# A change to a kernel

A Trainium2 kernel in raw Bass. Each change is traced through the code before it is run; then its result is given, and at the end why.

## The inputs

From the reference program:

~~~python
D_MODEL = 2048
BATCH = 1
SEQ = 256
DEPTH = 1
N_MEM = 256
D_MIX = 2 * D_MODEL
D_SSD = D_MIX // 2
D_SC = D_MIX - D_SSD
SSD_HEADDIM = 64
SSD_HEADS = D_SSD // SSD_HEADDIM
SSD_GROUPS = 4
SSD_STATE = 128
SSD_CONV = 4
SSD_CHUNK = 256
D_XBC = D_SSD + 2 * SSD_GROUPS * SSD_STATE
DT_MIN = 1e-3
DT_MAX = 1e-1
SC_CONV = 3
SC_GROUPS = 16
XA_HEADS = 4
XA_HEADDIM = 128
D_XA = XA_HEADS * XA_HEADDIM
D_FF = ((8 * D_MODEL + 3 * 256 - 1) // (3 * 256)) * 256
NORM_EPS = 1e-5
D_IN_PROJ = D_SSD + D_XBC + SSD_HEADS + 3 * D_SC
IN_SPLITS = [D_SSD,
             D_SSD + D_XBC,
             D_SSD + D_XBC + SSD_HEADS,
             D_SSD + D_XBC + SSD_HEADS + D_SC,
             D_SSD + D_XBC + SSD_HEADS + 2 * D_SC]
D_MIX_2 = D_MODEL
D_POOL = D_MIX_2 // 4
D_HYENA = 3 * D_MIX_2 // 8
D_GMLP = D_MIX_2 - D_POOL - D_HYENA
POOL_WINDOWS = (2, 4, 8, 16)
N_POOL_GROUPS = len(POOL_WINDOWS)
POOL_GROUP_DIM = D_POOL // N_POOL_GROUPS
HYENA_GROUP_DIM = 128
CHUNK = 128
def setup_inputs(seed=0):
    out = dict(first_inputs(seed))
    for name, value in second_inputs(seed + 1).items():
        if name != "x":
            out[name + "_2"] = value
    return out
def setup_inputs(seed=0):
    import zlib
    import numpy as np
    out = dict(_drawn_inputs(seed))
    spreads = {}
    factors = {'ssd_conv_b': 3.171,
     'd_skip': 6.956,
     'ssd_norm': 4.543,
     'sc_norm': 4.616,
     'mem_norm': 8.0,
     'norm_xa': 8.0,
     'norm_ffn': 4.46,
     'pool_b_2': 6.734,
     'hy_short_b_2': 8.0,
     'hy_filt_freq1_2': 8.0,
     'hy_filt_freq2_2': 23.059,
     'gm_ln_g_2': 3.082,
     'gm_ln_b_2': 8.0,
     'ffn_conv_b_2': 5.179,
     'norm_ffn_2': 3.046}
    for name, (base, spread) in spreads.items():
        noise = np.random.default_rng([zlib.crc32(name.encode()), seed]).standard_normal(out[name].shape)
        drawn = base * np.exp(spread * noise) if base else spread * noise
        out[name] = __import__('jax').numpy.asarray(drawn.astype(out[name].dtype))
    for name, factor in factors.items():
        out[name] = (out[name] * factor).astype(out[name].dtype)
    return out
~~~

## The kernel

This version passes the check below. Parts that the changes do not touch are left out, as marked.

~~~python
from collections import deque
import concourse.bass as bass
from concourse import mybir
F32 = mybir.dt.float32
F32R = mybir.dt.float32r
ALU = mybir.AluOpType
ACT = mybir.ActivationFunctionType
AX = mybir.AxisListType
L = 256
D = 2048
KT = 16
FT = 44
# ... lines 13 to 16 left out
NW = 4
# ... lines 18 to 43 left out
A_ATT = dict(kT=0, v=1024)
# ... lines 45 to 51 left out
class Queue:
    def __init__(self, name, sem):
        self.name, self.sem, self.n, self.items = name, sem, 0, []
    def add(self, fn, waits, inc):
        tok = None
# ... lines 57 to 59 left out
        self.items.append((flat(waits), fn, inc))
# ... lines 61 to 82 left out
        self.ap, self.free = ap, []
# ... lines 84 to 86 left out
    def take(self):
        assert self.slots, "no buffer left"
        return self.slots.popleft()
    def give(self, slot, *toks):
        slot.free = flat(toks)
        self.slots.append(slot)
def program(nc, T_):
    sems = []
    def sem(name):
        g = nc.semaphore(name)
        s = g.__enter__()
        sems.append(g)
# ... lines 99 to 126 left out
    def act(fn, *w):
        return q["act"].add(fn, w, True)
    def dve(fn, *w):
        return q["dve"].add(fn, w, True)
    def pool(fn, *w):
        return q["pool"].add(fn, w, True)
# ... lines 133 to 139 left out
    def done():
        return [(x.sem, x.n) for x in q.values() if x.n and x.name != "sp"]
    def P(name, i=0, n=1, p=128):
        return par[0:p, POFF[name] + i:POFF[name] + i + n]
    def a_(off, n, p=128):
        return A[0:p, off:off + n]
    TR = Ring([Tt[:, i * 256:(i + 1) * 256] for i in range(NT)])
# ... lines 147 to 155 left out
    def load_mem(i):
        dma("sp", s_mem[i], memT[:, i * 1024:(i + 1) * 1024], T_["memT"][:, i * 1024:(i + 1) * 1024])
# ... lines 158 to 160 left out
        s.free = [t_pad]
    dve(lambda e: e.tensor_tensor(gg[:, :], P("norm_final", 0, 16), P("norm_mix_2", 0, 16), ALU.mult), t_par)
    def load_x(i):
        dma("sp", s_x[i], hT[:, i * 1024:(i + 1) * 1024], T_["xT"][:, i * 1024:(i + 1) * 1024])
    h = [[None] for _ in range(KT)]
    def hk(k):
        return hT[:, k * 256:(k + 1) * 256]
    def rsqrt(v, y, u, t, vfree=None):
        t1 = act(lambda e: e.activation(u, v, ACT.Sqrt), t, vfree)
        yield
        t2 = dve(lambda e: e.reciprocal(y, u), t1, vfree)
        t3 = dve(lambda e: e.tensor_tensor(u, y, y, ALU.mult), t2)
        t4 = dve(lambda e: e.scalar_tensor_tensor(u, u, -0.5, v, ALU.mult, ALU.mult), t3)
        return dve(lambda e: e.scalar_tensor_tensor(y, u, 1.5, y, ALU.add, ALU.mult), t4)
    def split(items):
        out = []
        for X, k, src, tok, free, *g in items:
            hi = X[:, k * 512:k * 512 + 256]
            sc = g[0] if g else 1.0
            out.append([act(lambda e, hi=hi, src=src, sc=sc: e.activation(hi, src, ACT.Copy, scale=sc), tok, free,
                            t_par if g else None)])
        yield
        for n, (X, k, src, tok, free, *g) in enumerate(items):
# ... lines 184 to 188 left out
            out[n].append(dve(fn, out[n][0], tok, free))
        return out
    root_tok = [None]
    class Norm:
        def __init__(self, n):
            self.n, self.i, self.bank, self.acc, self.atok = n, 0, AUX.take(), None, None
        def pair(self, srcs, scales=(1.0, 1.0)):
            ss = []
            for (src, tok), sc in zip(srcs, scales):
                s = TR.take()
                ss.append((s, act(lambda e, s=s, src=src, sc=sc: e.activation(s.ap, src, ACT.Square, scale=sc), tok, s.free)))
# ... lines 200 to 202 left out
            (s0, t0), (s1, t1) = ss
            if i == self.n - 2:
                root_tok[0] = act(lambda e: e.activation(root[:, :], ones[:, 0:1], ACT.Sqrt), t_ones, root_tok[0])
            if i < self.n - 1:
                t = pool(lambda e: e.tensor_tensor(s0.ap, s0.ap, s1.ap, ALU.add), t0, t1)
# ... lines 208 to 215 left out
            t = dve(lambda e: e.tensor_tensor(s0.ap, s0.ap, s1.ap, ALU.add), t0, t1)
            TR.give(s1, t)
            ps, acc = self.bank.ap[:, 0:256], self.acc
            yield
            t1 = pe(lambda e: e.matmul(ps, ones[:, :], acc.ap, start=True, stop=False), self.atok, t_ones, self.bank.free)
            yield
            self.tok = pe(lambda e: e.matmul(ps, ones[:, :], s0.ap, start=False, stop=True), t)
            TR.give(acc, t1)
            TR.give(s0, self.tok)
        def finish(self, n, eps, keep, kfree=None):
            assert self.i == self.n
            v, u = TR.take(), TR.take()
            ps = self.bank.ap[:, 0:256]
            t = dve(lambda e: e.tensor_scalar(v.ap, ps, 1.0 / n, eps, ALU.mult, ALU.add), self.tok, v.free)
            AUX.give(self.bank, t)
            t = yield from rsqrt(v.ap, keep, u.ap, t, [u.free, kfree])
            TR.give(v, t)
# ... lines 233 to 255 stand in the diff
        for i, g in enumerate(groups):
            units.append(dict(src=W[col, g], g=g, kn=kn, w=w, X=X, post=post if i == n - 1 else None,
                              start=i == 0, stop=i == n - 1, mode=mode, col=col, pre=pre if i == 0 else None))
    s_raw = [sem(f"d_raw{i}") for i in range(NRAW)]
    raw_free = [[] for _ in range(NRAW)]
    w_free = [[] for _ in range(NW)]
# ... lines 262 to 266 left out
    def split_unit(i):
        s, r = i % NW, i % NRAW
        src, hi, lo = raw[:, r * UN:(r + 1) * UN], wh[:, s * UN:(s + 1) * UN], wl[:, s * UN:(s + 1) * UN]
        t1 = act(lambda e: e.activation(hi, src, ACT.Copy), raw_tok[i], w_free[s])
        t2 = dve(lambda e: e.tensor_tensor(lo, src, hi.bitcast(F32), ALU.subtract), t1, w_free[s])
        raw_free[r] = [t1, t2]
        split_tok[i] = [t1, t2]
# ... lines 274 to 276 left out
        before = None
# ... lines 278 to 289 left out
    def advance():
        for c in list(chains):
            if c[2] or c not in chains:
                continue
            c[2] = True
            try:
                next(c[1])
                c[2] = False
            except StopIteration:
                chains.remove(c)
    def finish_chains(name=None):
        while any(name is None or c[0] == name for c in chains):
# ... lines 302 to 307 left out
    def chain(name, gen):
        c = [name, gen, True]
        chains.append(c)
        try:
            next(gen)
            c[2] = False
        except StopIteration:
            chains.remove(c)
    def drain(name=None):
        while any(name is None or c[0] == name for c in tasks):
# ... lines 318 to 322 left out
    def run():
        pair = [0]
        dma("sp", s_par, par[:, :], T_["par"])
# ... lines 326 to 328 left out
        dma("sp", s_id, ident[:, :], T_["ident"])
        start()
        n_split = 0
        for i, u in enumerate(units):
            while n_split < min(2 * i + 1, i + 1 + SPLIT_AHEAD, len(units)):
# ... lines 334 to 341 left out
            if u["pre"]:
                u["pre"]()
            s, w, kn = i % NW, u["w"], u["kn"]
            p = pair[0] % 2
            nb = 2 if w == 256 else 1
            while u["start"] and not all(bank_free[p]):
                advance()
            for kk in range(kn):
                k = u["g"] * kn + kk
                x, xt = u["X"](k)
                for c in range(nb):
                    bank = banks[2 * p + c]
                    st, sp = u["start"] and kk == 0, u["stop"] and kk == kn - 1
                    last = c == nb - 1 and kk == kn - 1
                    wt = [split_tok[i] if kk == 0 and c == 0 else None, xt, bank_free[p][c] if st else None]
                    b0 = s * UN + kk * w
                    if u["mode"] == "A":
                        W1, W2 = wh[:, b0 + 128 * c:b0 + 128 * c + 128], wl[:, b0 + 128 * c:b0 + 128 * c + 128]
                        pe(lambda e, bank=bank, W1=W1, x=x, st=st: e.matmul(bank[:, :], W1, x, start=st, stop=False),
                           *wt, inc=False)
                        t = pe(lambda e, bank=bank, W2=W2, x=x, sp=sp: e.matmul(bank[:, 0:256], W2, x[:, 0:256],
                                                                               start=False, stop=sp), inc=last)
                    else:
                        W1, W2 = wh[:, b0:b0 + 256], wl[:, b0:b0 + 256]
                        xh, xl = x[:, c * 128:c * 128 + 128], x[:, 256 + c * 128:384 + c * 128]
                        for m, (l, r) in enumerate([(xh, W1), (xh, W2), (xl, W1)]):
                            t = pe(lambda e, bank=bank, l=l, r=r, st=st, sp=sp, m=m: e.matmul(
                                bank[:, 0:256], l, r, start=st and m == 0, stop=sp and m == 2),
                                *wt, inc=last and m == 2)
            w_free[s] = [t]
            if u["post"]:
                fr = [[] for _ in range(nb)]
                chain(u["post"].__name__, u["post"]([u["col"] * nb + c for c in range(nb)],
# ... lines 375 to 378 left out
            advance()
            step()
    def X1k(k):
        while x1tok[k] is None:
            advance()
        return X1[:, k * 512:(k + 1) * 512], x1tok[k]
    def XGk(k):
        while xgtok[k % 16] is None:
            advance()
            step()
        return XG[:, (k % 16) * 512:(k % 16 + 1) * 512], xgtok[k % 16]
    x1tok, xgtok = [None] * 16, [None] * 16
    x1free = [[]]
    kT = lambda i: a_(A_ATT["kT"] + 256 * i, 256)
    vv = lambda mt: a_(A_ATT["v"] + 512 * mt, 512)
    kT_tok, v_tok = [None] * 4, []
    scale_buf = [RS[:, 0:256], RS[:, 256:512]]
    scale_n = [0]
    def new_scale():
        scale_n[0] += 1
# ... lines 399 to 412 stand in the diff
            toks[k + i] = out[i]
    def input_norm(src, tok, gain, X, toks, key):
        n = Norm(8)
        for k in range(0, 16 + LAG, 2):
# ... lines 417 to 422 left out
        res[key] = (ap, t, i)
    res = {}
    def use_scale(key):
        rs_now["key"] = key
    memc = a_(A_MEM + 4096, 2)
    def fast(gen, n):
        i = 0
        for _ in gen:
            i += 1
            if i % n == 0:
                yield
    def mem_task():
# ... lines 435 to 440 stand in the diff
                   tok, bk.free, t_id)
        yield
        t = act(lambda e: e.activation(memc, bk.ap[:, 0:256:128], ACT.Copy), t)
        AUX.give(bk, t)
        tm["memc"] = t
        scale_last[i] = scale_last[i] + [t]
    def start_x():
# ... lines 448 to 457 stand in the diff
    def post_v(cts, bks, tok, frs):
        col = cts[0] // 2
        while "memc" not in tm:
            yield
        for mt in range(2):
            t = act(lambda e, mt=mt: e.activation(vv(mt)[:, col * 256:(col + 1) * 256], bks[mt][:, 0:256], ACT.Copy,
                                                  scale=memc[:, mt:mt + 1]), tok, tm["memc"])
            v_tok.append(t)
            frs[mt].append(t)
        yield
    tm = {}
    for c in range(2):
        proj(T_["w_k"], c, range(4), XGk, post_k)
    for c in range(2):
        proj(T_["w_v"], c, range(4), XGk, post_v, mode="B")
# ... lines 473 to 476 left out
    def conv(items, ntap, off, wname, nch, bname=None):
        ts = []
        for src, out, wi, stok, ofree in items:
            b = P(bname, wi) if bname else 0.0
            ts.append(act(lambda e, src=src, out=out, wi=wi, b=b: e.activation(
                out, src[:, off:off + 256], ACT.Identity, scale=P(wname, wi), bias=b), stok, ofree, t_par))
        yield
        for k in range(1, ntap):
            for n, (src, out, wi, stok, ofree) in enumerate(items):
                ts[n] = dve(lambda e, k=k, src=src, out=out, wi=wi: e.scalar_tensor_tensor(
                    out, src[:, off + k:off + k + 256], P(wname, k * nch + wi), out, ALU.mult, ALU.add), ts[n], stok)
        return ts
    am = A_MIX
    Uo, Co, Vo = ([a_(am[n] + 256 * i, 256) for i in range(2)] for n in "UCV")
# ... lines 491 to 503 stand in the diff
                         ts[i], u_tok[i], rr[i].free)
            TR.give(ss[i], ts[i])
        ufree[0] = list(ts)
        yield
        j = cts[0] - 32
        ts = yield from conv([(rr[i].ap, Co[i], j + i, ts[i], cfree[0]) for i in range(2)], 3, 1, "sc_w", 16)
        c_tok[:] = ts
# ... lines 511 to 521 stand in the diff
            TR.give(ss[i], ts[i])
        cfree[0] = list(ts)
        yield
        V, sq, v, u, y = (a_(am[n], 512) for n in ("V", "sq", "n0", "n1", "n2"))
        t = act(lambda e: e.activation(sq, V, ACT.Square), ts, scfree[0])
# ... lines 527 to 534 left out
        tt = [dve(lambda e, i=i: e.scalar_tensor_tensor(Vo[i], Vo[i], P("sc_norm", j + i), y[:, 256 * i:256 * i + 256],
                                                        ALU.mult, ALU.mult), t) for i in range(2)]
        scfree[0] = tt
        out = yield from split([(XG, j + i, Vo[i], tt[i], xgfree[0]) for i in range(2)])
        vfree[0] = out
        for i in range(2):
            xgtok[j + i] = out[i]
    scfree = [None]
    xgfree = [[]]
    def begin_sc():
        begin_mix()
        xgfree[0] = done()
# ... lines 547 to 570 stand in the diff
        t4 = act(lambda e: e.activation(b1, x, ACT.Abs), t3)
        t5 = act(lambda e: e.activation(b1, b1, ACT.Exp, scale=-1.0), t4)
        t14 = act(lambda e: e.activation(al[:, 0:1], P("a_log", p=32), ACT.Exp), t_par)
        yield
# ... lines 575 to 591 left out
        for n, (src, tk) in enumerate([(acs, t17), (b4, t13)]):
# ... lines 593 to 596 left out
        yield
        t = act(lambda e: e.activation(dcol, bk.ap[:, 0:128], ACT.Copy), t)
        AUX.give(bk, t)
        tm["dt"] = t
# ... lines 601 to 610 stand in the diff
            yield
            for i in range(2):
                RR.give(rr[i], ts[i])
                out, ofree = dstf(i0 + i)
                t2 = act(lambda e, i=i, out=out: e.activation(out, ss[i].ap, ACT.Silu), ts[i], ofree)
                TR.give(ss[i], t2)
                tm[("xbc", i0 + i)] = t2
                if i0 + i >= 20:
                    tasks.append(["cb", cb_task(i0 + i - 20), 0])
        return post
    def bc_dst(i):
        o = am["BT"] + 256 * (i - 16)
        return a_(o, 256), None
    def cb_task(g):
# ... lines 625 to 628 left out
        B, C = a_(am["BT"] + 256 * g, 256), a_(am["CT"] + 256 * g, 256)
# ... lines 630 to 633 left out
        t = dve(lambda e: e.tensor_tensor(a_(am["cbm"] + 384 * g, 384), bk.ap[:, 0:384], mask, ALU.mult), t, tm["mask"])
        AUX.give(bk, t)
        tm[("cb", g)] = t
    xsfree, zsfree = [[] for _ in range(8)], [[] for _ in range(8)]
    def XS(j):
        return a_(am["XS"] + 256 * (j % 8), 256)
# ... lines 640 to 648 stand in the diff
            tasks.append([f"ssd{j // 4}", ssd_task(j), 0])
    dfree, mfree, xfree = [None, None], [None, None], [None, None]
    gacc = {}
    def ssd_task(j):
# ... lines 653 to 655 left out
        for st in range(2):
            t1 = pe(lambda e, st=st: e.transpose(tb.ap[:, 128 * st:128 * st + 128], xs[:, 128 * st:128 * st + 128], ident[:, :]),
                    xt, tb.free, t_id)
        for hh in range(2):
            t2 = pe(lambda e, hh=hh: e.matmul(bb.ap[:, 256 * hh:256 * hh + 256],
# ... lines 661 to 663 left out
        xdt = a_(am["xdt"][q_], 256)
        for st in range(2):
# ... lines 666 to 669 left out
            t3 = dve(lambda e, o=o, i0=i0, i1=i1: e.tensor_tensor(o, i0, i1, ALU.mult), t1, tm["dt"], xfree[q_])
        Dd, M = a_(am["D"][q_], 768), a_(am["M"][q_], 768)
        for hh in range(2):
            for st in range(2):
# ... lines 674 to 676 left out
                t4 = act(lambda e, o=o, i0=i0, sc=sc: e.activation(o, i0, ACT.Relu, scale=-1.0, bias=sc),
                         t2, tm["dt"], dfree[q_])
        AUX.give(bb, t4)
        t5 = act(lambda e: e.activation(Dd, Dd, ACT.Exp, scale=-1.0), t4)
        yield
        cb = a_(am["cbm"] + 384 * g, 384)
# ... lines 683 to 699 left out
        t8 = dve(lambda e: e.scalar_tensor_tensor(xs, xs, P("d_skip", j), yo, ALU.mult, ALU.add), t7, t1, t_par)
        AUX.give(tb, t8)
        yield
        t9 = pool(lambda e: e.tensor_tensor(xs, xs, ZS(j), ALU.mult), t8, tm[("z", j)])
        zsfree[j % 8] = [t9]
# ... lines 705 to 708 left out
        while j % 4 and gacc.get("n") != j:
# ... lines 710 to 717 left out
        if j % 4 == 3:
            chain(f"norm{g}", ssd_norm_task(g, gacc["s"], gacc["t"]))
    def ssd_norm_task(g, acc, t):
# ... lines 721 to 724 left out
        v, rs = TR.take(), TR.take()
        t = dve(lambda e: e.tensor_scalar(v.ap, bk.ap[:, 0:256], 1.0 / 512, 1e-5, ALU.mult, ALU.add), t, v.free)
        AUX.give(bk, t)
        rt = yield from rsqrt(v.ap, rs.ap, acc.ap, t, rs.free)
# ... lines 729 to 735 stand in the diff
                  for i in (n0, n0 + 1)]
            out = yield from split([(XG, n0 + i, XS(n0 + i), ts[i], xgfree[0]) for i in range(2)])
            for i in range(2):
                xgtok[n0 + i] = out[i]
                xsfree[(n0 + i) % 8] = out[i]
        TR.give(rs, ts)
    def xs_dst(i):
        drain(f"ssd{i // 4 - 2}")
        finish_chains(f"norm{i // 4 - 2}")
        return XS(i), xsfree[i % 8]
# ... lines 746 to 757 stand in the diff
                if k == 0:
                    cur[0] = Norm(8)
                    x1free[0] = done()
                src, tk = [hk(k), hk(k + 1)], h[k:k + 2]
                if k == 0:
                    x1tok[:] = [None] * 16 if gains else x1tok
                    if key == "fin":
                        cur2[0] = Norm(8)
                if gains:
                    yield from gained(k, src, tk, gains, X1, x1tok, x1free[0])
                yield from cur[0].pair(list(zip(src, tk)))
                if key == "fin":
                    yield from cur2[0].pair(list(zip(src, tk)), [P("norm_final", k), P("norm_final", k + 1)])
                if key == "out":
                    for i in range(2):
                        h[k + i] = act(lambda e, i=i: e.activation(hk(k + i), hk(k + i), ACT.Copy, scale=P("norm_final_2", k + i)),
                                       h[k + i])
                if k == 14:
                    while cur[0].i < 8 or (key == "fin" and cur2[0].i < 8):
                        yield
                    ap, si, fr = new_scale()
                    rt = yield from cur[0].finish(D, eps, ap, fr)
                    if key == "fin":
                        yield from second_norm("norm_final", ap, rt)
                    else:
                        res[key] = (ap, rt, si)
        return post
    def second_norm(gain, r1, rt):
        bank, n2 = cur2[0].bank, cur2[0]
        v, u, y = TR.take(), TR.take(), TR.take()
        t = dve(lambda e: e.scalar_tensor_tensor(v.ap, bank.ap[:, 0:256], 1.0 / D, r1, ALU.mult, ALU.mult), n2.tok, rt, v.free)
        AUX.give(bank, t)
# ... lines 790 to 796 left out
        res["fin"] = (ap, t, si)
        yield
        yield
        for k in range(16):
            h[k] = dve(lambda e, k=k: e.scalar_tensor_tensor(hk(k), hk(k), P(gain, k), r1, ALU.mult, ALU.mult), rt, h[k], x1tok[k])
            if k % 2 == 1:
                yield
        scale_last[1 - si] = h[15]
# ... lines 805 to 844 stand in the diff
    def att_task(hd, t):
        yield
        qT = a_(ax["qT"] + 256 * hd, 256)
        sb = AUX.take()
        for st in range(2):
            t = pe(lambda e, st=st: e.matmul(sb.ap[:, 256 * st:256 * st + 256], qT[:, 128 * st:128 * st + 128], kT(hd),
                                             start=True, stop=True), t, kT_tok[hd], sb.free)
        yield
        Pp, PT = a_(ax["P"] + 512 * hd, 512), a_(ax["PT"] + 512 * hd, 512)
        st_ = a_(ax["st"] + 16 * hd, 16)
        tt = []
        for st in range(2):
            mx, nb, sm, ri = (st_[:, 8 * st + i:8 * st + i + 1] for i in range(4))
            src = sb.ap[:, 256 * st:256 * st + 256]
            o = Pp[:, 256 * st:256 * st + 256]
            ta = dve(lambda e, mx=mx, src=src: e.tensor_reduce(mx, src, AX.X, ALU.max), t, pfree[0])
            tb = dve(lambda e, nb=nb, mx=mx: e.tensor_scalar(nb, mx, -SC, None, ALU.mult), ta)
            tt.append((tb, nb, sm, ri, src, o))
        tq = []
        for tb, nb, sm, ri, src, o in tt:
            tc = act(lambda e, nb=nb, sm=sm, src=src, o=o: e.activation(o, src, ACT.Exp, bias=nb, scale=SC, accum_out=sm),
                     tb, ta)
            td = dve(lambda e, sm=sm, ri=ri: e.reciprocal(ri, sm), tc)
            tq.append(dve(lambda e, o=o, ri=ri: e.tensor_scalar(o, o, ri, None, ALU.mult), td))
# ... lines 869 to 877 left out
        t = act(lambda e: e.activation(PT, pb.ap[:, :], ACT.Copy), t)
# ... lines 879 to 886 left out
        t = act(lambda e: e.activation(s.ap, ob.ap[:, 0:256], ACT.Copy), t, s.free)
        AUX.give(ob, t)
        [xgtok[hd]] = yield from split([(XG, hd, s.ap, t, xgfree[0])])
        TR.give(s, xgtok[hd])
    def pre_q():
        begin("xa")
        pfree[0] = done()
        xgfree[0] = pfree[0]
        xgtok[:] = [None] * 16
    for c in range(2):
        proj(T_["w_q"], c, range(4), X1k, post_q, pre=pre_q if c == 0 else None)
    for c in range(8):
        proj(T_["w_o"], c, [0], XGk, residual((lambda k: P("norm_ffn", k), "ffn", 1e-5)))
# ... lines 900 to 910 left out
    def filter_task(fr):
        F, G, dec, w3, hf = (a_(af[n], w) for n, w in (("F", 1024), ("G", 1024), ("dec", 1536), ("w3", 1536), ("hf", 3072)))
        feat, w1, w2 = a_(af["feat"], 256, 33), a_(af["w1"], 64, 33), a_(af["w2"], 64, 64)
        z, kk, z2 = (a_(af["s"] + 256 * i, 256, 64) for i in range(3))
        K = a_(af["K"], 3840).rearrange("p (m c) -> p m c", m=5)
        dma("sp", s_f1, feat, T_["feat"], fr)
        dma("sp", s_f1, w1, T_["f_w1"], fr)
        dma("sp", s_f1, w2, T_["f_w2"], fr)
        t_f1 = dma("sp", s_f1, w3[0:64, :], T_["f_w3"], fr)
        dma("sp", s_fil, F, T_["dftF"], fr)
        dma("sp", s_fil, G, T_["dftG"], fr)
        t_fil = dma("sp", s_fil, dec, T_["decay"], fr)
        for _ in range(8):
            yield
        bk = AUX.take()
        t = pe(lambda e: e.matmul(bk.ap[0:64, 0:256], w1, feat, start=True, stop=True), t_f1, bk.free)
        yield
        t = dve(lambda e: e.tensor_scalar(z, bk.ap[0:64, 0:256], P("f_b1", p=64), P("f_fr1", p=64), ALU.add, ALU.mult), t, t_par)
# ... lines 929 to 939 stand in the diff
        for st in range(2):
            for c in range(4):
                bk = AUX.take()
                t = pe(lambda e, st=st, c=c, bk=bk: e.matmul(bk.ap[:, 0:384], z2[:, 128 * st:128 * st + 128],
# ... lines 944 to 950 left out
                thf.append(t)
                yield
        tk = {}
        for m in range(4):
            for c in range(2):
# ... lines 956 to 965 left out
                tk[m, c] = act(lambda e, m=m, c=c, bk=bk: e.activation(K[:, m, 384 * c:384 * c + 384], bk.ap[:, 0:384], ACT.Copy), t)
# ... lines 967 to 975 left out
    slot_free = [[] for _ in range(16)]
    SG = [None, None]
    def pre_ffn():
        begin("ffn")
        fr = done()
        for i in range(16):
# ... lines 982 to 990 stand in the diff
            SG[i] = ss[i]
    def product(cts, ss, ts, gate):
        gg = list(SG)
        for i in range(2):
# ... lines 995 to 997 left out
        k = cts[0]
        out = yield from split([(XG, (k + i) % 16, ss[i].ap, ts[i], slot_free[(k + i) % 16]) for i in range(2)])
        for i in range(2):
            xgtok[(k + i) % 16] = out[i]
# ... lines 1002 to 1010 stand in the diff
        def p(cts, bks, tok, frs):
            if cts[1] == 15:
                for k in kts:
                    slot_free[k % 16] = [tok]
# ... lines 1015 to 1017 left out
    def ready(kts):
        def f():
            while not all(k in made for k in kts):
                advance()
        return f
    def ffn(Wg, Wu, Wd, pg, pu, pre, norm):
        chunks = [list(range(8 * c, 8 * c + 8)) for c in range(4)] + [list(range(32, 36)), list(range(36, 44))]
        nextc = 0
        for p in range(FT // 2):
            proj(Wg, p, range(4), X1k, pg, pre=pre if p == 0 else None)
            proj(Wu, p, range(4), X1k, pu)
            done_t = 2 * p
            while nextc < 4 and chunks[nextc][-1] < done_t:
                kts = chunks[nextc]
                for c in range(8):
                    proj(Wd, c, [k // 4 for k in kts[::4]], XGk, after_down(kts, residual()),
                         pre=ready(kts) if c == 0 else None)
                nextc += 1
        kts = chunks[4]
        for c in range(8):
            proj(Wd, c, [8], XGk, after_down(kts, residual()), pre=ready(kts) if c == 0 else None)
        kts = chunks[5]
        for c in range(8):
            proj(Wd, c, [k // 4 for k in kts[::4]], XGk, after_down(kts, residual(norm)), pre=ready(kts) if c == 0 else None)
    ffn(T_["w_gate"], T_["w_up"], T_["w_down"], post_gate, post_up, pre_ffn,
# ... lines 1043 to 1046 left out
    def pre_b2():
        drain_tasks()
        begin("fin")
        fr = done()
        for dst, name in ((a_(ab["IF"], 1024), "dftI"), (a_(ab["ws"], 768), "gm_ws"), (a_(ab["bs"], 768), "gm_bs"),
                          (a_(ab["wp"], 512), "pool_w"), (g_(gb["gain"], 1536), "gm_gb")):
            tm["b2"] = dma("sp", s_b2, dst, T_[name], fr)
        tm["b2free"] = fr
        xgtok[:] = [None] * 16
# ... lines 1056 to 1064 stand in the diff
            RR.give(r, t)
        return ts
    zT = lambda e: a_(ab["z"] + 256 * e, 256)
    ztoks = [None] * 6
# ... lines 1069 to 1073 left out
    def post_hx1(cts, bks, tok, frs):
        e0 = cts[0] - 10
        ss = [TR.take() for _ in "ab"]
        ts = yield from cconv(bks, tok, frs, [(s.ap, s.free) for s in ss], [6 + e0, 7 + e0], "hy_w", "hy_b", 18)
# ... lines 1078 to 1080 left out
        if e0 == 4:
            tasks.append(["hyena", hyena_task(), 0])
    def post_hx0(cts, bks, tok, frs):
        e0 = cts[0] - 4
        x0toks[e0:e0 + 2] = yield from cconv(bks, tok, frs, [(a_(ab["x0"] + 256 * (e0 + i), 256), tm["b2free"]) for i in range(2)],
                                             [e0, e0 + 1], "hy_w", "hy_b", 18)
    def transposes(src, toks, dst, fr):
        out = []
        for st in range(2):
            for c in range(2):
# ... lines 1091 to 1098 left out
                t = act(lambda e, o=o, bk=bk: e.activation(o, bk.ap[:, 0:384], ACT.Copy), t, fr)
                AUX.give(bk, t)
                out.append(t)
        tm["tr"] = out
    def hyena_task():
        K = a_(ab["K"], 3840).rearrange("p (m c) -> p m c", m=5)
        F, IF = a_(ab["F"], 1024), a_(ab["IF"], 1024)
# ... lines 1106 to 1113 left out
        for hf in range(2):
            sl = slice(384 * hf, 384 * hf + 384)
            tf = []
            for m in range(4):
# ... lines 1118 to 1124 left out
                t = act(lambda e, m=m, bk=bk: e.activation(zf[:, m, :], bk.ap[:, 0:384], ACT.Copy), t, zfree)
                AUX.give(bk, t)
                tf.append(t)
# ... lines 1128 to 1130 left out
            for m in range(2):
# ... lines 1132 to 1134 left out
                t1 = dve(lambda e, zr=zr, kr=kr: e.tensor_tensor(ta, zr, kr, ALU.mult), *w)
                t2 = pool(lambda e, zi=zi, ki=ki: e.tensor_tensor(tb, zi, ki, ALU.mult), *w)
                t3 = dve(lambda e, zr=zr, ki=ki: e.tensor_tensor(tc, zr, ki, ALU.mult), *w)
                t4 = pool(lambda e, zi=zi, k2=k2: e.tensor_tensor(zi, zi, k2, ALU.mult), t2, *w)
                yield
                t5 = dve(lambda e, zr=zr: e.tensor_tensor(zr, ta, tb, ALU.subtract), t1, t2, t3)
# ... lines 1141 to 1146 left out
            for i in range(3):
# ... lines 1148 to 1153 left out
                zfree.append(t)
                yield
                t = dve(lambda e, e_=e_, bk=bk: e.scalar_tensor_tensor(zT(e_), zT(e_), P("hy_skip", e_), bk.ap[:, 0:256],
# ... lines 1157 to 1160 left out
    def hyena_out():
        while "zf_done" not in tm:
            yield
        for e0 in (0, 2, 4):
            items = []
            for e_ in (e0, e0 + 1):
                x0 = a_(ab["x0"] + 256 * e_, 256)
                t = dve(lambda e, e_=e_, x0=x0: e.tensor_tensor(x0, x0, zT(e_), ALU.mult), ztoks[e_], x0toks[e_])
                items.append((XG, 4 + e_, x0, t, [tm["zt_done"], tm["zf_done"]]))
            out = yield from split(items)
            xgtok[4 + e0:6 + e0] = out
            yield
# ... lines 1173 to 1182 stand in the diff
            TR.give(ss[i], vgtok[e0 + i])
        if e0 == 4:
            tasks.append(["gmlp", gmlp_task(), 0])
    def gmlp_task():
        vt = g_(gb["vt"], 1536)
        gain, bias = g_(gb["gain"], 768), g_(gb["gain"] + 768, 768)
        ws, bs = a_(ab["ws"], 768), a_(ab["bs"], 768)
# ... lines 1190 to 1193 left out
        for st in range(2):
# ... lines 1195 to 1197 left out
            rr, u, y = (sm.ap[:, 32 * st + 14 + i:32 * st + 15 + i] for i in range(3))
# ... lines 1199 to 1201 left out
            t1 = dve(lambda e, mv=mv, rr=rr: e.tensor_scalar(rr, mv[:, 1:2], 1e-5, None, ALU.add), t)
            t2 = act(lambda e, u=u, rr=rr: e.activation(u, rr, ACT.Sqrt), t1)
            yield
            t2 = dve(lambda e, u=u, y=y: e.reciprocal(y, u), t2)
            t3 = dve(lambda e, u=u, y=y: e.tensor_tensor(u, y, y, ALU.mult), t2)
            t3 = dve(lambda e, u=u, rr=rr: e.scalar_tensor_tensor(u, u, -0.5, rr, ALU.mult, ALU.mult), t3)
# ... lines 1208 to 1212 left out
            tv.append(t6)
# ... lines 1214 to 1216 left out
        for _ in range(3):
# ... lines 1218 to 1232 left out
    def pool_task(g, s, t0, pfr):
        half = 2 ** g
        w = 2 * half
        ce = a_(ab["rc"], 280)
# ... lines 1237 to 1241 left out
        t1 = dve(lambda e: e.tensor_tensor(d.ap[:, 0:8], d.ap[:, 0:8], P("rcnt", 16 * g, 8), ALU.mult), tc)
        t2 = dve(lambda e: e.tensor_tensor(d.ap[:, 248:256], d.ap[:, 248:256], P("rcnt", 16 * g + 8, 8), ALU.mult), tc)
        t3 = dve(lambda e: e.scalar_tensor_tensor(d.ap, d.ap, 1.0 / w, s.ap, ALU.mult, ALU.subtract), t1, t2)
# ... lines 1245 to 1250 left out
        t = pe(lambda e: e.matmul(bk.ap[:, 0:256], a_(ab["wp"] + 128 * g, 128), d.ap, start=True, stop=True), t3, tm["b2"], bk.free)
        yield
        t = dve(lambda e: e.tensor_scalar(d.ap, bk.ap[:, 0:256], P("pool_b", g), P("pool_scale", g), ALU.add, ALU.mult), t)
        AUX.give(bk, t)
        while "gain_done" not in tm:
            yield
        [xgtok[g]] = yield from split([(XG, g, d.ap, t, tm["gain_done"])])
        TR.give(d, xgtok[g])
# ... lines 1259 to 1267 stand in the diff
            tasks.append(["hout", hyena_out(), 0])
        for ct, s, t in zip(cts, ss, ts):
            tasks.append(["pool", pool_task_late(ct, s, t), 0])
        yield
# ... lines 1272 to 1281 stand in the diff
        drain("gmlp")
        ts = [dve(lambda e, i=i: e.tensor_tensor(ss[i].ap, ss[i].ap, vg(e0 + i), ALU.mult), ts[i], vgtok[e0 + i]) for i in range(2)]
        out = yield from split([(XG, 10 + e0 + i, ss[i].ap, ts[i], [tm["vt_done"], tm["zf_done"]]) for i in range(2)])
        for i in range(2):
            xgtok[10 + e0 + i] = out[i]
            TR.give(ss[i], out[i])
    W2 = T_["w_in_2"]
    first = True
    for base, n, post in ((8, 3, post_hv), (5, 3, post_hx1), (14, 3, post_gv), (2, 3, post_hx0), (0, 2, post_pool), (11, 3, post_gu)):
        for c in range(n):
# ... lines 1292 to 1298 stand in the diff
        fr = done()
        for i in range(16):
            slot_free[i] = fr
    def post_gate2(cts, bks, tok, frs):
        ss = [TR.take() for _ in "ab"]
        ts = yield from cconv(bks, tok, frs, [(s.ap, s.free) for s in ss], cts, "fc_w", "fc_b", 88)
# ... lines 1305 to 1308 left out
    def post_val2(cts, bks, tok, frs):
        ss = [TR.take() for _ in "ab"]
        ts = yield from cconv(bks, tok, frs, [(s.ap, s.free) for s in ss], [FT + c for c in cts], "fc_w", "fc_b", 88)
        yield
        yield from product(cts, ss, ts, dve)
    ffn(T_["w_gate_2"], T_["w_val_2"], T_["w_down_2"], post_gate2, post_val2, pre_ffn2,
# ... lines 1315 to 1317 left out
    rs_ap, rt, _ = res["out"]
    s_out = [sem(f"d_out{i}") for i in range(4)]
    outs = []
    for i, eng in ((3, pool), (0, dve), (1, dve), (2, dve)):
        o = hT[:, i * 1024:(i + 1) * 1024]
        o3 = o.rearrange("p (k t) -> p k t", k=4)
        t = eng(lambda e, o3=o3: e.tensor_tensor(o3, o3, rs_ap.unsqueeze(1).to_broadcast([128, 4, 256]), ALU.mult),
                rt, h[4 * i:4 * i + 4])
        outs.append(dma("sp", s_out[i], T_["out"][:, i * 1024:(i + 1) * 1024], o, t))
    with nc.Block() as block:
        @block.sync
        def _(eng):
            for waits, fn, _ in q["sp"].items:
# ... lines 1331 to 1336 left out
        def _(eng):
            q["pe"].play(eng)
        @block.vector
        def _(eng):
            q["dve"].play(eng)
        @block.scalar
        def _(eng):
            q["act"].play(eng)
        @block.gpsimd
        def _(eng):
# ... lines 1347 to 1352 left out
def kernel(**inputs):
# ... lines 1354 to 1358 left out
    I = {k: np.asarray(v) for k, v in inputs.items()}
# ... lines 1360 to 1397 left out
    P = {
# ... lines 1399 to 1444 left out
    T_ = {k: nc.dram_tensor(f"in_{k}", v.shape, mybir.dt.from_np(v.dtype), kind="ExternalInput").ap() for k, v in arr.items()}
    T_["out"] = nc.dram_tensor("out_0", (128, 4096), F32, kind="ExternalOutput").ap()
# ... lines 1447 to 1450 left out
~~~

## The check

Each version is built for the chip and then run in the instruction-level simulator with its race detector on. The run must end, and the outputs must be finite and agree with the reference within bounds. A version can fail by a data race, a semaphore race, a deadlock, NaN or inf, wrong values, a read of memory that it has not written, or a refusal by the build. The simulator fills memory that was never written with NaN and refuses most reads of bytes that still belong to an earlier tile.

## Change 1, to the kernel above

~~~diff
--- before.py
+++ after.py
@@ -233,23 +233,25 @@
             TR.give(u, t)
             return t
     rs_now = {}
-    def evac(pairs, tok, frees, scaled=True):
+    def evac(pairs, tok, frees):
+        key = rs_now["key"]
         ts = []
         for (bank, out, ofree), fr in zip(pairs, frees):
             tmp = TR.take()
             ts.append((tmp, act(lambda e, tmp=tmp, bank=bank: e.activation(tmp.ap, bank[:, 256:512], ACT.Copy), tok, tmp.free)))
-        res = []
+        out_t = []
         for (bank, out, ofree), fr, (tmp, t) in zip(pairs, frees, ts):
             t = dve(lambda e, tmp=tmp, bank=bank, out=out: e.tensor_tensor(out, bank[:, 0:256], tmp.ap, ALU.add), t, ofree)
             TR.give(tmp, t)
             fr.append(t)
-            res.append(t)
-        if scaled:
-            rs, rt, ri = scale()
-            for n, (bank, out, ofree) in enumerate(pairs):
-                res[n] = dve(lambda e, out=out: e.tensor_tensor(out, out, rs, ALU.mult), res[n], rt)
-            scale_last[ri] = res
-        return res
+            out_t.append(t)
+        while key not in res:
+            yield
+        rs, rt, ri = res[key]
+        for n, (bank, out, ofree) in enumerate(pairs):
+            out_t[n] = dve(lambda e, out=out: e.tensor_tensor(out, out, rs, ALU.mult), out_t[n], rt)
+        scale_last[ri] = out_t
+        return out_t
     units = []
     def proj(W, col, groups, X, post, w=256, kn=UK, mode="A", pre=None):
         n = len(groups)
@@ -399,14 +401,6 @@
         i = scale_n[0] % 2
         return scale_buf[i], i, scale_last[i]
     scale_last = [[], []]
-    def scale_ready():
-        key = rs_now["key"]
-        while key not in res:
-            yield
-    def scale():
-        while rs_now["key"] not in res:
-            advance()
-        return res[rs_now["key"]]
     def gained(k, src, tok, gain, X, toks, free):
         out = yield from split([(X, k + i, src[i], tok[i], free, gain(k + i)) for i in range(2)])
         for i in range(2):
@@ -435,6 +429,8 @@
         yield from input_norm(lambda k: memT[:, k * 256:(k + 1) * 256], t_mem, lambda k: P("mem_norm", k), XG, xgtok, "mem")
         ap, tok, i = res["mem"]
         yield
+        yield
+        yield
         bk = AUX.take()
         for st in range(2):
             t = pe(lambda e, st=st: e.transpose(bk.ap[:, 128 * st:128 * st + 128], ap[:, 128 * st:128 * st + 128], ident[:, :]),
@@ -448,10 +444,9 @@
         chain("n1", fast(input_norm(hk, t_x, lambda k: P("norm_mix", k), X1, x1tok, "x"), 2))
     def start():
         use_scale("mem")
-        chain("mem", fast(mem_task(), 3))
+        chain("mem", fast(mem_task(), 2))
     def post_k(cts, bks, tok, frs):
-        yield from scale_ready()
-        r = evac([(b, kT(ct), None) for ct, b in zip(cts, bks)], tok, frs)
+        r = yield from evac([(b, kT(ct), None) for ct, b in zip(cts, bks)], tok, frs)
         for ct, t in zip(cts, r):
             kT_tok[ct] = t
         yield
@@ -491,13 +486,11 @@
     cfree, vfree, ufree = [None], [None], [None]
     u_tok, c_tok = [None, None], [None, None]
     def post_u(cts, bks, tok, frs):
-        yield from scale_ready()
-        u_tok[:] = evac([(b, Uo[i], ufree[0]) for i, b in enumerate(bks)], tok, frs)
+        u_tok[:] = yield from evac([(b, Uo[i], ufree[0]) for i, b in enumerate(bks)], tok, frs)
         yield
     def post_c(cts, bks, tok, frs):
-        yield from scale_ready()
         ss, rr = [TR.take() for _ in "ab"], [RR.take() for _ in "ab"]
-        ts = evac([(b, s.ap, s.free) for b, s in zip(bks, ss)], tok, frs)
+        ts = yield from evac([(b, s.ap, s.free) for b, s in zip(bks, ss)], tok, frs)
         yield
         for i in range(2):
             ts[i] = pool(lambda e, i=i: e.tensor_tensor(rr[i].ap[:, 3:259], ss[i].ap, Uo[i], ALU.mult),
@@ -511,11 +504,10 @@
         for r, t in zip(rr, ts):
             RR.give(r, t)
     def post_b(cts, bks, tok, frs):
-        yield from scale_ready()
         j = cts[0] - 16
         finish_chains("post_c")
         ss = [TR.take() for _ in "ab"]
-        ts = evac([(b, s.ap, s.free) for b, s in zip(bks, ss)], tok, frs)
+        ts = yield from evac([(b, s.ap, s.free) for b, s in zip(bks, ss)], tok, frs)
         yield
         for i in range(2):
             ts[i] = pool(lambda e, i=i: e.tensor_tensor(Vo[i], ss[i].ap, Co[i], ALU.mult), ts[i], c_tok[i], vfree[0])
@@ -547,24 +539,22 @@
         scfree[0] = xgfree[0]
         ufree[0] = xgfree[0]
         xgtok[:] = [None] * 16
-    for j in range(8):
-        proj(T_["w_sc"], j, range(4), X1k, post_u, pre=begin_sc if j == 0 else None)
-        proj(T_["w_sc"], 16 + j, range(4), X1k, post_c)
-        proj(T_["w_sc"], 8 + j, range(4), X1k, post_b)
     mask = a_(am["mask"], 384)
     s_mask = sem("d_mask")
     dtb = [a_(am["dtb"] + 256 * i, 256, 32) for i in range(8)]
     dcol = a_(am["dcol"], 128)
     acs = dtb[7]
     def post_dt(cts, bks, tok, frs):
-        yield from scale_ready()
         bank, fr = bks[0], frs[0]
         ps = [bank[0:32, 0:256], bank[0:32, 256:512]]
         x, b1, b2, b3, b4, al, b6 = dtb[:7]
         t1 = act(lambda e: e.activation(b1, ps[1], ACT.Copy), tok)
         t2 = dve(lambda e: e.tensor_tensor(x, ps[0], b1, ALU.add), t1)
         fr.append(t2)
-        rs, rt, _ = scale()
+        key = rs_now["key"]
+        while key not in res:
+            yield
+        rs, rt, _ = res[key]
         t2 = dve(lambda e: e.tensor_tensor(x, x, rs[0:32, :], ALU.mult), t2, rt)
         t3 = dve(lambda e: e.tensor_scalar(x, x, P("dt_bias", p=32), None, ALU.add), t2, t_par)
         yield
@@ -601,10 +591,9 @@
         tm["acs"] = t17
     def post_xbc(dstf):
         def post(cts, bks, tok, frs):
-            yield from scale_ready()
             i0 = cts[0] - 16
             rr = [RR.take() for _ in "ab"]
-            ts = evac([(b, r.ap[:, 3:259], r.free) for b, r in zip(bks, rr)], tok, frs)
+            ts = yield from evac([(b, r.ap[:, 3:259], r.free) for b, r in zip(bks, rr)], tok, frs)
             yield
             ss = [TR.take() for _ in "ab"]
             ts = yield from conv([(rr[i].ap, ss[i].ap, i0 + i, ts[i], ss[i].free) for i in range(2)], 4, 0, "conv_w", 24, "conv_b")
@@ -640,9 +629,8 @@
     def ZS(j):
         return a_(am["ZS"] + 256 * (j % 8), 256)
     def post_z(cts, bks, tok, frs):
-        yield from scale_ready()
         drain(f"ssd{cts[0] // 4 - 2}")
-        r = evac([(b, ZS(j), zsfree[j % 8]) for j, b in zip(cts, bks)], tok, frs)
+        r = yield from evac([(b, ZS(j), zsfree[j % 8]) for j, b in zip(cts, bks)], tok, frs)
         yield
         for j, t in zip(cts, r):
             tm[("z", j)] = act(lambda e, j=j: e.activation(ZS(j), ZS(j), ACT.Silu), t)
@@ -729,7 +717,7 @@
         TR.give(acc, rt)
         TR.give(v, rt)
         yield
-        while "osc" not in tm:
+        while ("osc", g // 2) not in tm:
             yield
         for n0 in (4 * g, 4 * g + 2):
             ts = [dve(lambda e, i=i: e.scalar_tensor_tensor(XS(i), XS(i), P("ssd_norm", i), rs.ap, ALU.mult, ALU.mult), rt)
@@ -746,12 +734,21 @@
     def residual(norm=None):
         def post(cts, bks, tok, frs):
             k = cts[0]
-            for o in (0, 256):
+            if norm and k == 14:
+                for o in (0, 256):
+                    for i, b in enumerate(bks):
+                        h[k + i] = dve(lambda e, i=i, b=b, o=o: e.tensor_tensor(hk(k + i), hk(k + i), b[:, o:o + 256], ALU.add),
+                                       tok, h[k + i])
+                for i in range(2):
+                    frs[i].append(h[k + i])
+            else:
                 for i, b in enumerate(bks):
-                    h[k + i] = dve(lambda e, i=i, b=b, o=o: e.tensor_tensor(hk(k + i), hk(k + i), b[:, o:o + 256], ALU.add),
-                                   tok, h[k + i])
-            for i in range(2):
-                frs[i].append(h[k + i])
+                    s = TR.take()
+                    t1 = act(lambda e, s=s, b=b: e.activation(s.ap, b[:, 256:512], ACT.Copy), tok, s.free)
+                    t2 = dve(lambda e, i=i, b=b: e.tensor_tensor(hk(k + i), hk(k + i), b[:, 0:256], ALU.add), t1, h[k + i])
+                    h[k + i] = pool(lambda e, i=i, s=s: e.tensor_tensor(hk(k + i), hk(k + i), s.ap, ALU.add), t1, t2)
+                    TR.give(s, h[k + i])
+                    frs[i] += [t1, t2]
             yield
             if norm:
                 gains, key, eps = norm
@@ -805,40 +802,47 @@
     cur, cur2 = [None], [None]
     def begin(key):
         use_scale(key)
+    proj(T_["w_dt"], 0, range(2), X1k, post_dt, w=128, kn=8, pre=begin_sc)
+    for j in range(8):
+        proj(T_["w_sc"], j, range(4), X1k, post_u)
+        proj(T_["w_sc"], 16 + j, range(4), X1k, post_c)
+        proj(T_["w_sc"], 8 + j, range(4), X1k, post_b)
     def pre_bc():
         tm["mask"] = dma("sp", s_mask, mask, T_["mask"])
-    proj(T_["w_dt"], 0, range(2), X1k, post_dt, w=128, kn=8, pre=pre_bc)
     for c in range(4):
-        proj(T_["w_zx"], 16 + c, range(4), X1k, post_xbc(bc_dst))
+        proj(T_["w_zx"], 16 + c, range(4), X1k, post_xbc(bc_dst), pre=pre_bc if c == 0 else None)
     def pre_ssd():
         finish_chains()
         fr = done()
         dfree[:] = mfree[:] = xfree[:] = [fr] * 2
         for i in range(8):
             xsfree[i] = zsfree[i] = fr
-    def pre_third():
-        xgfree[0] = done()
-        xgtok[:] = [None] * 16
-        tm["osc"] = True
+    def pre_half(i):
+        def f():
+            xgfree[0] = done()
+            xgtok[8 * i:8 * i + 8] = [None] * 8
+            tm["osc", i] = True
+        return f
     for g in range(4):
         for c in range(2):
             proj(T_["w_zx"], 8 + 2 * g + c, range(4), X1k, post_xbc(xs_dst),
-                 pre=pre_ssd if g == c == 0 else pre_third if g == 2 and c == 0 else None)
+                 pre=pre_ssd if g == c == 0 else pre_half(0) if g == 2 and c == 0 else None)
         for c in range(2):
             proj(T_["w_zx"], 2 * g + c, range(4), X1k, post_z)
         if g == 1:
             for c in range(8):
-                proj(T_["w_osc"], c, range(4), XGk, residual())
+                proj(T_["w_osc"], c, [0, 1], XGk, residual())
     for c in range(8):
-        proj(T_["w_ossd"], c, range(2), XGk, residual())
+        proj(T_["w_osc"], c, [2, 3], XGk, residual())
+    for c in range(8):
+        proj(T_["w_ossd"], c, [0, 1], XGk, residual(), pre=pre_half(1) if c == 0 else None)
     for c in range(8):
         proj(T_["w_ossd"], c, [2, 3], XGk, residual((lambda k: P("norm_xa", k), "xa", 1e-5)))
     ax = A_XA
     SC = 128.0 ** -0.5
     pfree = [[]]
     def post_q(cts, bks, tok, frs):
-        yield from scale_ready()
-        r = evac([(b, a_(ax["qT"] + 256 * ct, 256), pfree[0]) for ct, b in zip(cts, bks)], tok, frs)
+        r = yield from evac([(b, a_(ax["qT"] + 256 * ct, 256), pfree[0]) for ct, b in zip(cts, bks)], tok, frs)
         yield
         for ct, t in zip(cts, r):
             chain("att", att_task(ct, t))
@@ -929,11 +933,13 @@
         t = sine(z, kk, t)
         yield
         yield
+        yield
         t = pe(lambda e: e.matmul(bk.ap[0:64, 0:256], w2, z, start=True, stop=True), t)
         yield
         t = dve(lambda e: e.tensor_scalar(z2, bk.ap[0:64, 0:256], P("f_b2", p=64), P("f_fr2", p=64), ALU.add, ALU.mult), t)
         AUX.give(bk, t)
         tz = sine(z2, kk, t)
+        yield
         yield
         yield
         thf = []
@@ -982,9 +988,8 @@
             slot_free[i] = fr
         tasks.append(["filter", filter_task(fr), 0])
     def post_gate(cts, bks, tok, frs):
-        yield from scale_ready()
         ss = [TR.take() for _ in "ab"]
-        ts = evac([(b, s.ap, s.free) for b, s in zip(bks, ss)], tok, frs)
+        ts = yield from evac([(b, s.ap, s.free) for b, s in zip(bks, ss)], tok, frs)
         yield
         for i in range(2):
             g_tok[i] = act(lambda e, i=i: e.activation(ss[i].ap, ss[i].ap, ACT.Silu), ts[i])
@@ -1002,9 +1007,8 @@
             made.add(k + i)
             TR.give(ss[i], out[i])
     def post_up(cts, bks, tok, frs):
-        yield from scale_ready()
         ss = [TR.take() for _ in "ab"]
-        ts = evac([(b, s.ap, s.free) for b, s in zip(bks, ss)], tok, frs)
+        ts = yield from evac([(b, s.ap, s.free) for b, s in zip(bks, ss)], tok, frs)
         yield
         yield from product(cts, ss, ts, dve)
     def after_down(kts, post):
@@ -1056,9 +1060,8 @@
     def drain_tasks():
         drain()
     def cconv(bks, tok, frs, outs, wis, wname, bname, nch):
-        yield from scale_ready()
         rr = [RR.take() for _ in "ab"]
-        ts = evac([(b, r.ap[:, 3:259], r.free) for b, r in zip(bks, rr)], tok, frs)
+        ts = yield from evac([(b, r.ap[:, 3:259], r.free) for b, r in zip(bks, rr)], tok, frs)
         yield
         ts = yield from conv([(rr[i].ap, outs[i][0], wis[i], ts[i], outs[i][1]) for i in range(2)], 3, 2, wname, nch, bname)
         for r, t in zip(rr, ts):
@@ -1173,10 +1176,9 @@
     vg = lambda e: a_(ab["vg"] + 256 * e, 256)
     vgtok = [None] * 6
     def post_gv(cts, bks, tok, frs):
-        yield from scale_ready()
         e0 = cts[0] - 28
         ss = [TR.take() for _ in "ab"]
-        ts = evac([(b, s.ap, s.free) for b, s in zip(bks, ss)], tok, frs)
+        ts = yield from evac([(b, s.ap, s.free) for b, s in zip(bks, ss)], tok, frs)
         yield
         for i in range(2):
             vgtok[e0 + i] = act(lambda e, i=i: e.activation(vg(e0 + i), ss[i].ap, ACT.Gelu_apprx_tanh), ts[i], tm["b2free"])
@@ -1259,9 +1261,8 @@
     pf = [None]
     cones = [a_(ab["rc"] + 288, 256), None]
     def post_pool(cts, bks, tok, frs):
-        yield from scale_ready()
         ss = [TR.take() for _ in "ab"]
-        ts = evac([(b, s.ap, s.free) for b, s in zip(bks, ss)], tok, frs)
+        ts = yield from evac([(b, s.ap, s.free) for b, s in zip(bks, ss)], tok, frs)
         if cts[0] == 0:
             pf[0] = tm["b2free"]
             cones[1] = dve(lambda e: e.memset(cones[0], 1.0), pf[0])
@@ -1272,10 +1273,9 @@
     def pool_task_late(ct, s, t):
         yield from pool_task(ct, s, t, pf[0])
     def post_gu(cts, bks, tok, frs):
-        yield from scale_ready()
         e0 = cts[0] - 22
         ss = [TR.take() for _ in "ab"]
-        ts = evac([(b, s.ap, s.free) for b, s in zip(bks, ss)], tok, frs)
+        ts = yield from evac([(b, s.ap, s.free) for b, s in zip(bks, ss)], tok, frs)
         yield
         ts = [act(lambda e, i=i: e.activation(ss[i].ap, ss[i].ap, ACT.Gelu_apprx_tanh), ts[i]) for i in range(2)]
         yield
@@ -1292,7 +1292,9 @@
             proj(W2, base + c, range(4), X1k, post, pre=pre_b2 if first else None)
             first = False
     for c in range(8):
-        proj(T_["w_out_2"], c, range(4), XGk, residual((lambda k: P("norm_ffn_2", k), "ffn2", 1e-6)))
+        proj(T_["w_out_2"], c, [0, 1], XGk, residual())
+    for c in range(8):
+        proj(T_["w_out_2"], c, [2, 3], XGk, residual((lambda k: P("norm_ffn_2", k), "ffn2", 1e-6)))
     def pre_ffn2():
         begin("ffn2")
         made.clear()
~~~

### Trace

1. Hunks in order.
- `evac` becomes a generator: it captures `key` at entry and waits for `res[key]` after the ACT copy and DVE add; touches TR slots, banks, `scale_last`.
- `scale_ready` and `scale` are removed.
- `mem_task` gains two yields; `fast(mem_task(), 2)`.
- `post_k`, `post_u`, `post_c`, `post_b`, `post_xbc`, `post_z`, `post_q`, `post_gate`, `post_up`, `cconv`, `post_gv`, `post_pool`, `post_gu` use `yield from evac`.
- The `w_sc` projections move behind `w_dt`; `post_dt` waits for `res[key]` inline; touches `dtb`, `dcol`, AUX.
- `ssd_norm_task` waits for `("osc", g // 2)`.
- `residual` gains an ACT/DVE/Pool branch with a TR slot; touches `hk`, `frs`.
- `w_dt` runs first with `pre=begin_sc`; the mask DMA moves to the first `w_zx` unit.
- `pre_half(i)` resets half of `xgtok`; `w_osc` is split into groups [0,1] and [2,3].
- `filter_task` gains yields.
- `w_out_2` is split into [0,1] and [2,3].

2. New `residual` branch, operands. ACT reads `b[:, 256:512]` from PSUM into SBUF. DVE adds `hk` and one PSUM input. Pool touches only `hk` and `s.ap`, both SBUF, so GpSimd stays off PSUM. Can ACT and DVE meet on one bank? `t2` waits on `t1`, so they are ordered. The bank is released by `frs[i] += [t1, t2]`, an in-place extension of the list that `evac` would append to. The slot returns with `TR.give(s, h[k + i])`, after Pool's read.

3. `h` tokens across engines. `h[k + i]` is now a Pool token. The next `t2` waits on `h[k + i]`; `gained` and `pair` take `tk = h[k:k + 2]`; `second_norm` and the output stage wait on `h[k]`. With `norm` and k = 14, the DVE branch waits on `tok, h[k + i]`, which covers the earlier Pool write. In `key == "out"`, the ACT scaling of `hk` follows the ACT Square as before and waits on `h[k + i]`. Apart from that ACT Square and the ACT scaling after it, these accesses are ordered by tokens.

4. XG halves, by hand. Group g covers k-tiles 4g..4g+3. `w_osc` [0,1] after g = 1 reads tiles 0..7. `pre_half(0)` runs at g = 2, takes `done()` after those matmuls are queued, and clears `xgtok[0:8]`. Norms 0 and 1 write tiles 0..7 with that `xgfree[0]`. `w_osc` [2,3] reads tiles 8..15, whose tokens are still those of `post_b`. `pre_half(1)` runs at the first `w_ossd` unit, after the `w_osc` [2,3] units, and frees norms 2 and 3 for tiles 8..15. Can they write early? `("osc", 1)` is unset until then. Can the build spin? `xs_dst` at g = 2 finishes norm0 and at g = 3 norm1, both needing only `("osc", 0)`. `w_ossd` [2,3] waits in `XGk` with `advance()` and `step()`. Norms 2 and 3 hold a TR slot `rs` for longer, beside the new `residual` takes; NT is left out, so ring exhaustion cannot be counted.

5. Sums. `w_osc` and `w_out_2` each cover groups 0..3 once, each half with its own start and stop, added into `hk`. The norm is attached to the last half only. Values are unchanged up to summation order.

6. `evac` with a late scale. Previously a post that calls `evac` queued nothing until `res[key]` existed. Now it takes TR slots, copies and adds, frees the bank, then yields. `fr.append(t)` comes before the wait, so `bank_free` fills at once. A post with key "fin" can hold RR or TR slots while `second_norm` needs three TR slots; the ring sizes are left out. With early bank release, later posts can start while earlier ones wait: `post_c` reads `u_tok[i]` after its own `evac` and one yield. Chains advance in list order, so `post_u` passes its wait and sets `u_tok` in the same round, before `post_c` uses it. `post_up` against `post_gate` for `SG` has the same order: the gate sets `SG` in the round after `evac`, ahead of `product` in that round.

7. `post_dt` moved to the front. Its first writes are `activation(b1, ps[1], ACT.Copy), tok` and `tensor_tensor(x, ps[0], b1, ALU.add), t1`. They wait on the matmul token only, with no free token. `b1` and `x` lie in A at `am["dtb"]`. In the old order they ran after 24 `w_sc` projections, with `done()` taken in `begin_sc` before the first. Now they directly follow the attention-memory stage, where `memc = a_(A_MEM + 4096, 2)`, `kT`, `vv` and possibly `memT` live in A. Is `dtb` laid over bytes the mem stage still uses? `A_MEM` and `A_MIX` are left out. What `tok` implies: PE matmuls complete in program order (the Trainium skill, "TensorE: Matmul & The Clock Gate"), so the `w_k` and `w_v` matmuls are finished, and they waited on the XG splits that read `memT`. The mem transposes sit earlier on PE if `post_v` of column 0 released its banks, which needs `tm["memc"]`.

8. The uncovered access of step 7. `post_v` of column 1 reads `memc` on ACT and waits on the last `w_v` matmul. The `w_dt` unit uses the other bank pair, so `tok` carries no wait on it. If `dtb` overlapped `memc`, the DVE write of `x` waits on `t1`, an ACT instruction queued after those reads, since `post_v` issues them at once when "memc" is known. ScalarE's queue is strict FIFO (the Trainium skill, "PSUM — Partial Sum Buffer"), which puts those reads ahead of `t1`. An overlap is not visible in the printed offsets, and `kT` and `vv` must stay live until `att_task`, so they cannot be shared with `dtb`.

9. The scale read in `post_dt`. It reads `rs[0:32, :]` and discards `ri`, with no `scale_last` entry. Buffers alternate: mem 1, x 0, xa 1, ffn 0. The x buffer is rewritten at "ffn", far behind SSD work that consumes `tm["dt"]`, which descends from that read.

10. `res["x"]` at the `w_dt` unit. `begin_sc` calls `begin_mix`, left out, before the unit, so `key` is set as for the old first `w_sc` unit. `X1k` spins on `x1tok`; the inline loop yields until the norm finishes. `post_dt` later takes an AUX bank while `post_b` norms also use AUX; the ring size is left out. `dtb`, `dcol` and `acs` must survive the `w_sc` phase, whose U, C, V, sq and n0..n2 buffers are also in `am`. In the old order `dtb` was written without a free token right after the last `post_b` was started, which needs disjoint bytes from those buffers; that fact supports survival here. The mask DMA, also without waits, is issued on SP after the same `w_sc` units as before.

11. Weighing. No printed line shows a certain fault. Open places rest on left-out constants: TR or AUX exhaustion at build (steps 4, 6, 10), and an overlap of `dtb` with mem-stage bytes (steps 7, 8). The riskiest new access is Pool's add into `hk`, closed by its waits `t1, t2` and by `TR.give(s, h[k + i])`; the XG reuse is closed by `xgfree[0] = done()` in `pre_half`, which the norms pick up only behind `while ("osc", g // 2) not in tm`. The forecast is a pass, with a data race in A or a build assertion next in likelihood.

Verdict before the run: it passes the check (chance of passing: 60 in 100).

### Result

The version passed the check.

## Why change 1 passed

A near version failed with a data race:

~~~text
PsumBankConflict: PSUM bank conflict (core 0): DVE READ(ps2) and the earlier Activation READ(ps2) both use PSUM bank 2, partitions 0-31, and nothing orders them: the earlier instruction is Activation instruction #451 and engine DVE is only synchronized with Activation instructions through #450.
Prior Instruction I-27342 : ACT Activation wait:S[s_pe]>=229 out=[dt.float32@T_61_set+512:[[3328, 128], [1, 256]]] in=[dt.float32@ps2_set+256:[[512, 128], [1, 256]], 0, 1, 0] func=ActivationFunctionType.Copy  update:S[s_act]++1
[cut]
~~~

From that version to this one:

~~~diff
--- before.py
+++ after.py
@@ -746,5 +746,5 @@
                     s = TR.take()
                     t1 = act(lambda e, s=s, b=b: e.activation(s.ap, b[:, 256:512], ACT.Copy), tok, s.free)
-                    t2 = dve(lambda e, i=i, b=b: e.tensor_tensor(hk(k + i), hk(k + i), b[:, 0:256], ALU.add), tok, h[k + i])
+                    t2 = dve(lambda e, i=i, b=b: e.tensor_tensor(hk(k + i), hk(k + i), b[:, 0:256], ALU.add), t1, h[k + i])
                     h[k + i] = pool(lambda e, i=i, s=s: e.tensor_tensor(hk(k + i), hk(k + i), s.ap, ALU.add), t1, t2)
                     TR.give(s, h[k + i])
~~~

The easiest place to break was the new branch of `residual`, where two engines read one PSUM bank: ScalarE copies `b[:, 256:512]` and VectorE adds `b[:, 0:256]`. The columns are disjoint and both accesses are reads, but the Trainium skill, "PSUM — Partial Sum Buffer", states that two engines on one bank and quadrant collide even then, with an error status and wrong data for the readers. The deciding line is `t2 = dve(... b[:, 0:256], ALU.add), t1, h[k + i])`: VectorE waits on `t1`, the copy's completion. Since `t1` waits on `tok`, the matmul is covered as well.

The near version waited on `tok` instead of `t1`, so both engines were released by the same matmul token with no order between them. Its message names a DVE read of `ps2` against an Activation Copy of `ps2_set+256`, 256 columns wide, which fits `b[:, 256:512]`: Activation #451, with DVE synchronized only through #450. The DVE instruction is not printed; it follows to be `t2`, since its waits are the only difference and the version with the wait on `t1` passes. Message and skill page agree.

The old `residual` read both halves on VectorE alone, and `evac` already made its add wait on its copy. Neither version's behaviour on a chip is shown: not run.

The trace in hindsight. The forecast was right. Step 2 decided it: it asked whether ACT and DVE meet on one bank and closed with "`t2` waits on `t1`", the line the near version lacked. Steps 4, 6 and 10 left ring exhaustion open on left-out sizes; the build finished, so no ring ran dry. Steps 7 and 8 left an overlap of `dtb` open on left-out offsets; the race detector reported no race there. Step 10 guessed at `begin_mix` and at disjoint bytes in `am`; the values agreed. Step 11 ranked Pool's add into `hk` as riskiest; the near version's failure lies in the shared bank of step 2.

To carry over. When a change splits the evacuation of one PSUM bank between ScalarE and VectorE, check that the second reader waits on the first reader's token and not just on the matmul's, even for reads of disjoint columns.
